# A change to a kernel

A Trainium2 kernel in Tile. Each change is traced through the code before it is run; then its result is given, and at the end why.

## The inputs

From the reference program:

~~~python
D_MODEL = 1024
BATCH = 1
SEQ = 1024
DEPTH = 2
GRID_W = 64
CTX_LEN = 256
N_EVEN = (DEPTH + 1) // 2
N_ODD = DEPTH // 2
EPS = 1e-6
ROPE_BASE = 10000.0
F32 = jnp.float32
S5_WIDTH = D_MODEL // 2
S5_GROUP = 16
S5_GROUPS = S5_WIDTH // S5_GROUP
S5_STATE = 64
MLA_HEADS = 8
MLA_NOPE = 64
MLA_ROPE = 32
MLA_V = 64
MLA_Q_RANK = D_MODEL // 4
MLA_KV_RANK = D_MODEL // 8
ATT_BLOCK = 128
EVEN_SIZES = (S5_WIDTH, MLA_Q_RANK, MLA_KV_RANK, MLA_ROPE)
EVEN_IN = sum(EVEN_SIZES)
EVEN_MIX = S5_WIDTH + MLA_HEADS * MLA_V
RET_HEADS = 4
RET_DK = 128
RET_DV = 128
RET_CHUNK = 128
RET_QK = RET_HEADS * RET_DK
RET_VW = RET_HEADS * RET_DV
RET_DECAY_OFFSETS = (0.0, 0.5)
HG_HEADS = 4
HG_DK = 128
HG_DV = 128
HG_CHUNK = 64
HG_QK = HG_HEADS * HG_DK
HG_VW = HG_HEADS * HG_DV
ODD_SIZES = (RET_QK, RET_QK, RET_VW, RET_VW, HG_QK, HG_QK, HG_QK, HG_VW, HG_VW)
ODD_IN = sum(ODD_SIZES)
ODD_MIX = RET_VW + HG_VW
D_FF = -(-8 * D_MODEL // (3 * 256)) * 256
~~~

The reference program's inputs, by name, type and shape:

~~~text
x: float32 [1, 1024, 1024]
c: float32 [1, 1024]
ctx: float32 [1, 256, 1024]
c_ctx: float32 [1024]
w_mod: float32 [2, 1024, 6144]
b_mod: float32 [2, 6144]
norm1_g: float32 [2, 1024]
norm2_g: float32 [2, 1024]
ffn_w1: float32 [2, 1024, 2816]
ffn_w3: float32 [2, 1024, 2816]
ffn_w2: float32 [2, 2816, 1024]
w_in_even: float32 [1, 1024, 928]
w_out_even: float32 [1, 1024, 1024]
s5_a_re: float32 [1, 2, 32, 64]
s5_a_im: float32 [1, 2, 32, 64]
s5_log_dt: float32 [1, 2, 32]
s5_b_re: float32 [1, 2, 32, 64, 16]
s5_b_im: float32 [1, 2, 32, 64, 16]
s5_c_re: float32 [1, 2, 32, 16, 64]
s5_c_im: float32 [1, 2, 32, 16, 64]
s5_d: float32 [1, 512]
s5_w_glu: float32 [1, 512, 512]
mla_q_norm: float32 [1, 256]
mla_w_uq: float32 [1, 256, 768]
mla_kv_norm: float32 [1, 128]
mla_w_ukv: float32 [1, 128, 1024]
w_in_odd: float32 [1, 1024, 4608]
w_out_odd: float32 [1, 1024, 1024]
ret_gn: float32 [1, 512]
hg_lb_logits: float32 [2, 512]
hg_gn: float32 [1, 512]
final_norm: float32 [1024]
~~~

## The kernel

This version passes the check below. Parts that the changes do not touch are left out, as marked.

~~~python
import itertools
import math
import types
import concourse.bass as bass
import concourse.tile as tile
from concourse import mybir
F32 = mybir.dt.float32
F32R = mybir.dt.float32r
I32 = mybir.dt.int32
AF = mybir.ActivationFunctionType
ALU = mybir.AluOpType
AX = mybir.AxisListType
PSUM = bass.MemoryType.PSUM
DRAM = bass.MemoryType.DRAM
P = 128
D = 1024
KT = D // P
CTX = 256
LAT = 1024
T = CTX + LAT
KS = 1
GROUP = 2000
DFF = 2816
NF = DFF // P
EPS = 1e-6
SEGS = ((0, 256, 1), (256, 512, 0), (768, 512, 0))
# ... lines 27 to 29 left out
NCH = T // 8
def build(tc, a):
    nc = tc.nc
    V, S, G, PE, Q = nc.vector, nc.scalar, nc.gpsimd, nc.tensor, nc.sync
    SC = 96.0 ** -0.5
    def tt(e, out, in0, in1, op):
        return e.tensor_tensor(out=out, in0=in0, in1=in1, op=op)
    def stt(out, in0, scalar, in1, op0, op1):
        return V.scalar_tensor_tensor(out=out, in0=in0, scalar=scalar, in1=in1, op0=op0, op1=op1)
    con = tc.alloc_tile_pool(name="con", bufs=1)
    big = tc.alloc_tile_pool(name="big", bufs=1)
    xpool = [None]
    def xa_tile(shape, dt, name):
        if xpool[0] is not None:
            xpool[0].release()
        xpool[0] = tc.alloc_tile_pool(name="xa_" + name, bufs=1, side="right", reuse_waits="tile")
        return xpool[0].tile(shape, dt, name=name)
    dram = tc.alloc_tile_pool(name="dram", bufs=1, space=DRAM)
    ident = con.tile([P, P], F32, name="ident")
    Q.dma_start(out=ident, in_=a["ident"])
    cols = con.tile([P, 64], F32, name="cols")
    Q.dma_start(out=cols, in_=a["cols"])
# ... lines 52 to 60 left out
    Q.dma_start(out=bmod, in_=a["bmod"])
    mod = con.tile([P, 2, 6, 2, KT], F32, name="mod")
# ... lines 63 to 68 left out
    Q.dma_start(out=cin, in_=a["cin"])
    cst = con.tile([P, KT, 32], F32, name="cst")
    V.memset(cst, 0.0)
    S.activation(out=cst[:, :, 0:2], in_=cin, func=AF.Silu)
# ... lines 73 to 76 left out
    S.activation(out=lb[:, 1:3], in_=lb[:, 1:3], func=AF.Exp)
    tt(V, lb[:, 2], lb[:, 1], lb[:, 2], ALU.add)
    V.reciprocal(out=lb[:, 2], in_=lb[:, 2])
    tt(V, lb[:, 0], lb[:, 1], lb[:, 2], ALU.mult)
    V.tensor_scalar(out=lb[:, 1], in0=lb[:, 0], scalar1=-1.0, scalar2=1.0, op0=ALU.mult, op1=ALU.add)
    def mod_done(l, part, ps, pp):
        sb = con.tile([P, 256], F32, name="modsb", tag="msb")
        S.copy(out=sb, in_=ps)
# ... lines 85 to 95 left out
        ps = []
        for k in range(KT):
            def step(split=False, k=k):
                if not ps:
                    ps.append(pp.tile([P, 256], F32, name="psmod", tag="mod", bufs=1))
                w = next(wp)
                Q.dma_start(out=w, in_=a["w_mod"][l, k * P:(k + 1) * P, part * D:part * D + D])
                def mm():
                    for j in range(4):
                        PE.matmul(ps[0][32 * j:32 * j + 32, :], cst[:, k, :], w[:, j * 256:(j + 1) * 256],
                                  start=(k == 0), stop=(k == KT - 1), tile_position=(0, 32 * j))
                    if k == KT - 1:
                        mod_done(l, part, ps[0], pp)
                if split:
                    return mm
                mm()
            yield step
    def mod_groups(l, raw, pp):
        for part in range(6):
# ... lines 115 to 132 left out
    def rsqrt(out, src, n, scale=1.0):
        v = con.tile([P, 8], F32, name="rsv", tag="rsv", bufs=2)[:, :n]
        V.tensor_scalar(out=v, in0=src, scalar1=scale, scalar2=EPS, op0=ALU.mult, op1=ALU.add)
        tt(G, out, v, nhalf[:, :n], ALU.pow)
    def rstd_col(acc, n, width, pp, tag="aux", bufs=1):
# ... lines 138 to 141 left out
        rs = con.tile([P, 4], F32, name="rs", tag="rs", bufs=3)[:, :n // P]
        rsqrt(rs, pc[:, 0:2 * (n // P):2], n // P)
        return rs
    def rstd_bc(rs, n, pp, tag="aux", bufs=1):
        pr = pp.tile([P, 512], F32, name="prow", tag=tag, bufs=bufs)
# ... lines 147 to 151 left out
    def split(e_hi, hi, lo, src):
        if e_hi is S:
            S.copy(out=hi, in_=src)
        else:
            e_hi.tensor_copy(out=hi, in_=src)
        tt(V, lo, src, hi.bitcast(F32), ALU.subtract)
    def norm_parts(x, pr, l, ps_, pa, hi, lo, wp, seg, tag="sq", bufs=3, width=512):
        t0, n, m = seg
        tms = {}
        def part(i, k):
            sh = mod[:, l, ps_, m, k:k + 1]
            h, g = hi[:, k, t0:t0 + n], lo[:, k, t0:t0 + n]
            if i == 0:
                tms[k] = wp.tile([P, width], F32, name="tm", tag=tag, bufs=bufs)[:, :n]
                stt(tms[k], x[:, k, t0:t0 + n], mod[:, l, pa, m, k:k + 1], pr, ALU.mult, ALU.mult)
                return
            tm = tms[k]
            if i == 1 and k % 2:
                S.activation(out=tm, in_=tm, func=AF.Identity, bias=sh)
                S.copy(out=h, in_=tm)
            elif i == 1:
                S.activation(out=h, in_=tm, func=AF.Identity, bias=sh)
            elif k % 2:
                tt(G, g, tm, h.bitcast(F32), ALU.subtract)
            else:
                stt(g, tm, sh, h.bitcast(F32), ALU.add, ALU.subtract)
        return part
    def norm_apply(x, pr, l, ps_, pa, hi, lo, wp, seg, tag="sq", bufs=2, width=512):
        part = norm_parts(x, pr, l, ps_, pa, hi, lo, wp, seg, tag, bufs, width)
# ... lines 181 to 187 left out
        PE.matmul(ps, wh, xh, start=start, stop=False)
        PE.matmul(ps, wh, xl, start=False, stop=False)
        PE.matmul(ps, wl, xh, start=False, stop=stop)
# ... lines 191 to 193 left out
        return V.tensor_scalar(out=out, in0=in0, scalar1=s1, scalar2=s2, op0=op0, op1=op1)
# ... lines 195 to 220 left out
        are, aim = prm[:, 0], prm[:, 1]
        dt, w1, w2, w3, mag = [new() for _ in range(5)]
# ... lines 223 to 228 left out
        k, r, r2, sn, cs = [new() for _ in range(5)]
# ... lines 230 to 252 left out
        V.reciprocal(out=den, in_=den)
# ... lines 254 to 275 left out
        V.tensor_copy(out=L12[:, 1, 1], in_=pwi[:, 8])
# ... lines 277 to 318 left out
        Q.dma_start(out=m_d[:, d, :, g0:g0 + 4].rearrange("p i g j k -> p i (g j k)"), in_=bm)
# ... lines 320 to 345 left out
        Q.dma_start(out=dk, in_=a["s5_mask"])
# ... lines 347 to 363 left out
    pp = tc.alloc_tile_pool(name="p1", bufs=1, reuse_waits="tile", space=PSUM)
    wp = tc.alloc_tile_pool(name="w1", bufs=1, reuse_waits="tile")
    prm = sa.tile([P, 3, 32], F32, name="prm")
    Q.dma_start(out=prm, in_=a["s5_a"])
# ... lines 368 to 375 left out
        t0, n, m = seg
        Q.dma_start(out=x[:, :, t0:t0 + n], in_=a["xT"][:, :, t0:t0 + n])
    early = wp.tile([P, 5120], F32, name="early", tag="early")
    ring = itertools.cycle([early[:, D * i:D * i + D] for i in range(4)])
    us = itertools.cycle([early[:, 4096 + 512 * i:4608 + 512 * i] for i in range(2)])
    def wev(src, raws=None):
        wh = wp.tile([P, KT, P], F32R, name="wh", tag="wh", bufs=3)
        wl = wp.tile([P, KT, P], F32R, name="wl", tag="wl", bufs=3)
# ... lines 384 to 386 left out
        for i, raw in enumerate(raws):
# ... lines 388 to 394 left out
    def wev_all(src, raws=None):
# ... lines 396 to 399 left out
        def __init__(self, seg):
            self.seg, self.k = seg, 0
            self.acc = xpool[0].tile([P, 512], F32, name="acc", bufs=2)
        def step(self, n):
            t0, w, m = self.seg
            for k in range(self.k, self.k + n):
                src = x[:, k, t0:t0 + w]
                if k == 0:
                    S.activation(out=self.acc[:, :w], in_=src, func=AF.Square)
                else:
                    sq = xpool[0].tile([P, 512], F32, name="sq", bufs=3)
                    S.activation(out=sq[:, :w], in_=src, func=AF.Square)
                    tt(V, self.acc[:, :w], self.acc[:, :w], sq[:, :w], ALU.add)
            self.k += n
        def col(self):
            return rstd_col(self.acc, self.seg[1], 0, pp, "pt")
    def mm_k(ps, w, seg, k):
        t0, n, m = seg
        mm3(ps, w[0][:, k, :], w[1][:, k, :], hh[:, k, t0:t0 + n], hl[:, k, t0:t0 + n], k == 0, k == KT - 1)
    def proj_mm(w, seg):
        ps = pp.tile([P, 512], F32, name="psmm", tag="mm", bufs=3)[:, :seg[1]]
# ... lines 421 to 424 left out
        t0, n, m = seg
        uS = next(us)[:, :n].rearrange("p (s n) -> p s n", s=8)
        S.copy(out=uS.rearrange("p s n -> p n s")[:, :, ::-1], in_=ps.rearrange("p (n s) -> p n s", s=8))
        Q.dma_start(out=u_d[:, i, :, t0 // 8:(t0 + n) // 8].rearrange("s c n -> c s n"), in_=uS)
# ... lines 429 to 431 left out
        for _ in range(n):
# ... lines 433 to 436 left out
        for _ in range(n):
# ... lines 438 to 441 left out
        t0, n, m = seg
# ... lines 443 to 447 left out
        rs = None
# ... lines 449 to 468 left out
        return rs, [(i, ps[i], seg) for i in range(3)]
    with tc.manual_schedule():
        load_x(SEGS[0])
        st = [Stats(seg) for seg in SEGS[:2]]
        st[0].step(8)
        m1, m0 = [list(mod_steps(0, part, ring, pp)) for part in (1, 0)]
        for step in m1[:3]:
            step()
        rs = st[0].col()
        for step in m1[3:6]:
            step()
        pr = rstd_bc(rs, CTX, pp)
        s5p = s5_powers(sa)
        next(s5p)
        for step in m1[6:]:
            step()
        for step in m0[:7]:
# ... lines 486 to 495 left out
        Q.dma_start(out=bcb[:, :, 0:512], in_=a["s5_bc"][:, 0:2].rearrange("p f g k -> p f (g k)"))
        Q.dma_start(out=bcc[:, :, 0:512], in_=a["s5_bc"][:, 2:4].rearrange("p f g k -> p f (g k)"))
# ... lines 498 to 506 left out
        rs, prev = three(w, SEGS[0], pr, [], st[1].col, after0)
        fl(2)
        st.append(Stats(SEGS[2]))
        pr = rstd_bc(rs, 512, pp)
        fm(2)
        rs, prev = three(w, SEGS[1], pr, prev, st[2].col, lambda k: st[2].step(2 if k == 0 else 1 if k < 7 else 0))
        pr = rstd_bc(rs, 512, pp)
        fm(4)
        _, prev = three(w, SEGS[2], pr, prev, None, lambda k: None)
# ... lines 516 to 529 left out
        for _ in range(n):
# ... lines 531 to 533 left out
    def raw():
        return sb.tile([P, KT, P], F32, name="wraw", tag="raw", bufs=3)
# ... lines 536 to 543 left out
        Q.dma_start(out=ug[16 * s:16 * s + 16], in_=u_d[s].rearrange("t (g k) n -> k (t g) n", k=16))
    Q.dma_start(out=ug_d, in_=ug)
    s5q(2)
    def lat_norm(seg):
        t0, n, m = seg
# ... lines 549 to 561 left out
    ws = [wev_all(a["w_even"][4 + i], [raw()]) for i in range(3)]
    for si, seg in enumerate(SEGS):
# ... lines 564 to 569 left out
    Q.dma_start(out=rope, in_=a["rope_m"])
    wkr = wp.tile([P, KT, 2, 64], F32R, name="wkr", tag="wh", bufs=3)
    rw = raw()[:, :, 0:64]
    Q.dma_start(out=rw, in_=a["w_kr"])
    split(S, wkr[:, :, 0], wkr[:, :, 1], rw)
    for (t0, n, m) in SEGS:
        ps = pp.tile([P, 512], F32, name="psmm", tag="mm", bufs=3)
# ... lines 577 to 583 left out
        S.copy(out=kt2[0:64, :n], in_=ps[64:128, :n])
# ... lines 585 to 590 left out
        S.copy(out=kt2[0:32, :n].bitcast(F32R), in_=kt1[0:32, :n])
        tt(V, kt1[0:32, :n], kt1[0:32, :n], kt2[0:32, :n], ALU.subtract)
        Q.dma_start(out=kr_d[0, :, tsl], in_=kt2[0:32, :n])
        Q.dma_start(out=kr_d[1, :, tsl], in_=kt1[0:32, :n])
# ... lines 595 to 599 left out
    for (src, th, tl) in ((a["w_uk"], ukh, ukl), (a["w_uv"], uvh, uvl)):
        rw = t512("wraw")
        Q.dma_start(out=rw, in_=src.rearrange("p h c -> p (h c)"))
# ... lines 603 to 608 left out
        Q.dma_start(out=ml[:, :gn], in_=min_d[:, d, g0:g0 + gn])
# ... lines 610 to 621 left out
    for j, (t0, n, m) in enumerate(SEGS):
# ... lines 623 to 628 left out
    Q.dma_start(out=wq, in_=a["w_uqr"])
# ... lines 630 to 632 left out
        for (t0, n, m) in SEGS:
# ... lines 634 to 662 left out
    def attention(wp, pp):
# ... lines 664 to 672 left out
        wx = [wp.tile([P, D], F32R, name=f"wx{i}") for i in range(4)]
# ... lines 674 to 722 left out
            B.st = wp.tile([P, 4, 4], F32, name="st", bufs=3)
# ... lines 724 to 774 left out
            of = wp.tile([P, 512], F32, name="of", bufs=2)
# ... lines 776 to 841 left out
            pr = pp.tile([P, 512], F32, name="pr", tag="S", bufs=4)[:, :P]
# ... lines 843 to 850 left out
        def y_gelu(i):
            yg.append(wp.tile([P, T], F32, name="yg", tag="pt", bufs=8))
            S.activation(out=yg[i].rearrange("p (n t) -> p t n", t=8), in_=ys[i], func=AF.Gelu_apprx_tanh)
        def y_split(i):
            tag, n = (("kb", 4), ("pt", 8))[i // 2]
            yh.append(wp.tile([P, T], F32R, name="yh", tag=tag, bufs=n))
            yl.append(wp.tile([P, T], F32R, name="yl", tag=tag, bufs=n))
            V.tensor_copy(out=yh[i], in_=yg[i])
            tt(G if i % 2 else V, yl[i], yg[i], yh[i].bitcast(F32), ALU.subtract)
        last = [[(m_unit, 15, "S", 4), (y_load, 2), (y_load, 3), (o_load, 0, 1, 2)], [(r_unit, 3, 4), (y_gelu, 0)],
# ... lines 861 to 866 left out
        slots = [(None, [(q_unit, 0, 1)])]
# ... lines 868 to 888 left out
        slots = slots[::-1]
        n = 0
        while slots or cq or px or pc or pd:
# ... lines 892 to 896 left out
            pair = cq.pop(0) if cq and (n > 5) else None
# ... lines 898 to 946 left out
        return yg, yh, yl, wx, [wp.tile([P, w], F32, name=n, bufs=2)[:, :512] for n, w in (("of", 512), ("mo", 576))]
# ... lines 948 to 955 left out
    flat = []
    with tc.manual_schedule():
        yg, yh, yl, wx, sgs = attention(wp, pp)
# ... lines 959 to 965 left out
    xpool[0] = tc.alloc_tile_pool(name="nrm", bufs=1, side="right", reuse_waits="tile")
# ... lines 967 to 974 left out
    for i in range(4):
# ... lines 976 to 980 left out
        raw = wp.tile([P, 4, P], F32, name="wgr", tag="t2k", bufs=6)
        Q.dma_start(out=raw, in_=a["w_glu"][i])
        wh = wp.tile([P, 4, P], F32R, name="wgh", tag="t2k", bufs=6)
        wl = wp.tile([P, 4, P], F32R, name="wgl", tag="t2k", bufs=6)
# ... lines 985 to 995 left out
    pre = []
    for t0, n, m in HSEGS[0]:
        pre.append(pp.tile([P, 512], F32, name="pso", tag="S", bufs=4))
# ... lines 999 to 1003 left out
    def wunit(src, rp=None):
        raw = rp.tile([P, KT, P], F32, name="fraw", bufs=4) if rp else ww.tile([P, KT, P], F32, name="wraw", tag="wr", bufs=2)
        Q.dma_start(out=raw, in_=src)
        wh = ww.tile([P, KT, P], F32R, name="wh", tag="wh", bufs=2)
        wl = ww.tile([P, KT, P], F32R, name="wl", tag="wl", bufs=2)
# ... lines 1009 to 1013 left out
    class Acc:
        def __init__(self, pool, segs, pre=""):
            self.acc = [pool.tile([P, n], F32, name=f"acc{pre}{i}") for i, (t0, n, m) in enumerate(segs)]
            self.segs, self.rs = segs, [None] * len(segs)
        def add(self, i, xd, d, pool, e=G):
            t0, n, m = self.segs[i]
            src, acc = xd[:, t0:t0 + n], self.acc[i]
            if d == 0:
                S.activation(out=acc, in_=src, func=AF.Square)
            else:
                sq = pool.tile([P, XW], F32, name="sq", tag="pu", bufs=PUB)[:, :n]
                S.activation(out=sq, in_=src, func=AF.Square)
                tt(e, acc, acc, sq, ALU.add)
        def col(self, i, pp):
            self.rs[i] = rstd_col(self.acc[i], self.segs[i][1], 0, pp)
        def bc(self, i, pp):
            return rstd_bc(self.rs[i], self.segs[i][1], pp)
    MIXK = (4, 5, 6, 7, 0, 1, 2, 3)
    def out_proj(l, x, load, w, hi, lo, segs, acc, pool, pp, order, pre=(), late=None, rp=None, save=None):
        ws = [None] * len(pre)
        for d in range(KT):
            done = d < len(pre)
            while len(ws) < min(d + 2, KT):
                ws.append(wunit(w[len(ws)], rp if len(ws) > len(pre) + 1 else None))
            if not done:
                wh, wl = ws[d]
# ... lines 1040 to 1054 left out
    def prep(l, ps_, pa, x, acc, segs, save, pp):
        for i, (t0, n, m) in enumerate(segs):
# ... lines 1057 to 1059 left out
            pr = acc.bc(i, pp)
# ... lines 1061 to 1066 left out
    def combos(x, nh, ops, xs):
        b11, b12 = x[:, 0:4, 0:nh], x[:, 0:4, nh:2 * nh]
        b21, b22 = x[:, 4:8, 0:nh], x[:, 4:8, nh:2 * nh]
# ... lines 1070 to 1090 left out
    class Ffn:
        def __init__(self, l, nh, segs, ops, ring, pool, rpool, pp, fill=lambda raw: iter(())):
            self.l, self.nh, self.segs, self.ops, self.ring, self.pool, self.pp = l, nh, segs, ops, ring, pool, pp
            self.pend, self.rpool, self.tpool = None, rpool, pool
            self.fill = fill(self.raw)
            self.pre = [self.raws("ffn_w1", 0), self.raws("ffn_w3", 0)]
# ... lines 1097 to 1101 left out
        def raw(self, src):
            r = self.rpool.tile([P, KT, P], F32, name="fraw", bufs=4)
            Q.dma_start(out=r if len(src.shape) == 3 else r.rearrange("p k c -> p (k c)"), in_=src)
            return r
        def raws(self, n, j):
            return [self.raw(a[n][self.l, 2 * j + i]) for i in range(2)]
        def wset(self, n, j):
            r1, r2 = self.pre.pop(0) if self.pre else self.raws(n, j)
            a11, a12, a21, a22 = r1[:, 0:4], r1[:, 4:8], r2[:, 0:4], r2[:, 4:8]
            s = [self.pool.tile([P, 4, P], F32, name="fsum", bufs=2) for _ in range(2)]
            w = [self.wsplit(a11)]
            tt(G, s[0], a21, a22, ALU.add)
            w.append(self.wsplit(s[0]))
            tt(G, s[1], s[0], a11, ALU.subtract)
            w.append(self.wsplit(s[1]))
            tt(G, s[0], a12, s[1], ALU.subtract)
            w.append(self.wsplit(s[0]))
            tt(G, a21, a11, a21, ALU.subtract)
            w.append(self.wsplit(a21))
            w.append(self.wsplit(a12))
            w.append(self.wsplit(a22))
            return w
        def ps(self):
            return self.pp.tile([P, 512], F32, name="psf", tag="p", bufs=6)
        def tmp(self):
            return self.tpool.tile([P, XW], F32, name="pu", tag="pu", bufs=PUB)[:, :self.nh]
        def seven(self, w, o, done, order=range(7)):
            nh = self.nh
            A, B, C = [self.ps()[:, :nh] for _ in range(3)]
            def prod(ps, i, start):
                (wh, wl), (xh, xl) = w[i], self.ops[i]
                for k in range(4):
                    mm = [(wh, xh), (wh, xl), (wl, xh)]
                    for j, (u, v) in enumerate(mm):
                        PE.matmul(ps, u[:, k], v[:, k], start=start and k == 0 and j == 0, stop=(k == 3 and j == 2),
                                  skip_group_check=True)
            p1, p5, u2, u3 = [self.tmp() for _ in range(4)]
            def step(i):
                if i == 0:
                    prod(A, 0, True)
                    S.copy(out=p1, in_=A)
                elif i == 1:
                    prod(C, 1, True)
                    S.copy(out=p5, in_=C)
                elif i == 2:
                    prod(B, 2, True)
                    tt(V, u2, p1, B, ALU.add)
                elif i == 3:
                    prod(C, 3, False)
                    tt(V, o[0], u2, C, ALU.add)
                    done(1, o[0])
                elif i == 4:
                    prod(B, 4, False)
                    tt(V, u3, p1, B, ALU.add)
                    tt(G, o[2], u3, p5, ALU.add)
                    done(3, o[2])
                elif i == 5:
                    prod(A, 5, False)
                    done(0, A)
                else:
                    prod(B, 6, False)
                    tt(V, o[1], p1, B, ALU.add)
                    done(2, o[1])
            for i in order:
                step(i)
        def pair(self, j):
            nh = self.nh
            s = self.pool.tile([P, 4, nh], F32, name="s")
            c = self.pool.tile([P, 3, nh], F32, name="c")
            g = [self.pool.tile([P, 4, nh], F32R, name=n) for n in ("gh", "gl")]
            self.seven(self.wset("ffn_w1", j), [s[:, i] for i in (1, 2, 3)],
                       lambda i, v: S.activation(out=s[:, i], in_=v, func=AF.Silu))
            self.w2()
            if 0 < j < NF // 2 - 1:
                next(self.fill, None)
            def gate(i, v):
                tt(G if i and j < NF // 2 - 1 else V, s[:, i], s[:, i], v, ALU.mult)
                split(S, g[0][:, i], g[1][:, i], s[:, i])
            self.seven(self.wset("ffn_w3", j), [c[:, i] for i in range(3)], gate)
            g = [v.rearrange("p (f t) n -> p f (t n)", f=2) for v in g]
            self.pend = j, g
        def w2_load(self):
            j, g = self.pend
            r = [self.raw(a["ffn_w2"][self.l, (2 * j + i) * P:(2 * j + i + 1) * P]) for i in range(2)]
            return [[self.wsplit(r[i][:, 4 * h:4 * h + 4]) for i in range(2)] for h in range(2)]
        def w2_units(self, w, units):
            g, x = self.pend[1], self.x
            ps = [self.ps() for _ in units]
            for f in range(2):
                for u, (i, d) in enumerate(units):
                    t0, n, m = self.p_segs[i]
                    wh, wl = w[d // 4][f]
                    mm3(ps[u][:, :n], wh[:, d % 4], wl[:, d % 4], g[0][:, f, t0:t0 + n], g[1][:, f, t0:t0 + n],
                        f == 0, f == 1)
            for u, (i, d) in enumerate(units):
                t0, n, m = self.p_segs[i]
                xd = x[:, d, t0:t0 + n]
                stt(xd, ps[u][:, :n], mod[:, self.l, 5, m, d:d + 1], xd, ALU.mult, ALU.add)
        def w2(self, first=4):
            if self.pend:
                w = self.w2_load()
                us = [(i, d) for d in range(KT) for i in range(len(self.p_segs))]
                self.w2_units(w, us[:first])
                for u in us[first:]:
                    self.w2_units(w, [u])
            self.pend = None
        def run(self, p, x, mid):
            self.x, self.p_segs = x, self.segs[p]
# ... lines 1210 to 1215 stand in the diff
    def stats(acc, segs, x, pool):
        for d in range(0, KT, 2):
            for d in (d, d + 1):
                for i in range(len(segs)):
                    acc.add(i, x[:, d], d, pool)
            yield
    def mix2(*v):
        return [x for y in zip(*v) for x in y]
    XW, PUB = 384, 5
    x_d = dram.tile([P, KT, T], F32, name="x_d")
    xs_d = dram.tile([2, P, KT, HALF[0]], F32, name="xs_d")
    x = two(HALF[0], 2)
    wf = tc.alloc_tile_pool(name="w5", bufs=1, reuse_waits="tile")
    pp = tc.alloc_tile_pool(name="p5", bufs=1, reuse_waits="tile", space=PSUM)
    opx = wf.tile([P, 7680], F32R, name="opx")
    accs = [Acc(xpool[0], HSEGS[0])]
    fr = tc.alloc_tile_pool(name="fr", bufs=1, side="right", reuse_waits="tile")
    for _ in range(4):
        fr.tile([P, KT, P], F32, name="fraw", bufs=4)
    v = slots([(opx, 0, 7680), (flat[0], 0, 5120), (flat[1], 0, 5120)], 1280, 14)
    ops = [[v[2 * i + j].rearrange("p (k t) -> p k t", k=4) for j in range(2)] for i in range(7)]
    rs = mix2(*[slots([(f, 5120, 10240)], 1024, 5) for f in flat])
    ww = tc.alloc_tile_pool(name="ww", bufs=1, reuse_waits="tile")
    for p in range(2):
        if p:
            accs.append(Acc(xpool[0], HSEGS[p]))
# ... lines 1242 to 1247 left out
        out_proj(0, x[p], load, a["w_oe"], mh[p], ml[p], HSEGS[p], accs[p], ww, pp, OK, () if p else [pre])
        if p == 0:
            for _ in itertools.chain(prep(0, 3, 4, x[0], accs[0], HSEGS[0], xs_d[0], pp), combos(x[0], 320, ops, xs_d[0])):
# ... lines 1251 to 1253 left out
    f = Ffn(0, 320, HSEGS, ops, itertools.cycle(rs), wp, fr, pp,
            lambda raw: mod_groups(1, raw, pp))
    cb = combos(x[1], 320, ops, xs_d[1])
    f.run(0, x[0], itertools.chain([0], prep(0, 3, 4, x[1], accs[1], HSEGS[1], xs_d[1], pp), itertools.islice(cb, 1)))
    next(cb)
    f.w2()
    acc = Acc(xpool[0], HSEGS[0])
    f.run(1, x[1], itertools.chain(stats(acc, HSEGS[0], x[0], wp),
                                   prep(1, 0, 1, x[0], acc, HSEGS[0], x_d[:, :, 0:HALF[0]], pp)))
    hh, hl = halves(HALF[0])
    f.ring = iter(rs[6:])
    w2 = f.w2_load()
    for k in range(KT):
        S.copy(out=hh[0][:, k], in_=x[0][:, k])
        tt(G if k % 2 else V, hl[0][:, k], x[0][:, k], hh[0][:, k].bitcast(F32), ALU.subtract)
    acc = Acc(xpool[0], HSEGS[1])
    with tc.manual_schedule(engines={PE.engine}):
        for i, d in itertools.product(range(2), range(KT)):
            if i or d > 3:
                f.w2_units(w2, [(i, d)])
            elif d == 0:
                f.w2_units(w2, [(0, j) for j in range(4)])
            acc.add(i, x[1][:, d], d, wp, V if i else G)
            if i == 1 and d == 4:
                acc.col(0, pp)
        pr = acc.bc(0, pp)
    norm_apply(x[1], pr, 1, 0, 1, hh[1], hl[1], wp, HSEGS[1][0], "pu", PUB, XW)
# ... lines 1281 to 1285 left out
    ww = tc.alloc_tile_pool(name="ww", bufs=1, reuse_waits="tile")
    with tc.tile_pool(name="w6b", bufs=1, reuse_waits="tile") as wp, tc.tile_pool(name="p6b", bufs=2, reuse_waits="tile", space=PSUM) as pp:
# ... lines 1288 to 1298 left out
        def ev_copy(dst):
            return lambda ps, t0, n: S.copy(out=dst[:, t0 - CTX:t0 - CTX + n], in_=ps)
        def ev_silu(dst):
            return lambda ps, t0, n: S.activation(out=dst[:, t0 - CTX:t0 - CTX + n], in_=ps, func=AF.Silu)
        qr = wp.tile([P, LAT], F32, name="qr", bufs=2)
        sg = wp.tile([P, LAT], F32, name="sg", bufs=2)
        first = [(wunit(a["w_odd"][16]), ev_copy(qr)), (wunit(a["w_odd"][32]), ev_silu(sg))]
# ... lines 1306 to 1356 left out
        def tail(c0, on, gn, sg, tile_i, mix=None):
# ... lines 1358 to 1461 left out
        for h in range(4):
            def ev_rope(dst, sc):
                def ev(ps, t0, n):
# ... lines 1465 to 1469 left out
                    r2 = wp.tile([P, 512], F32, name="r2")
# ... lines 1471 to 1483 left out
            for d in range(2):
                tt(G if d else V, qs[:, d], qT.rearrange("p (c t) -> p c t", c=8),
# ... lines 1486 to 1496 left out
            if h == 3:
                flat = [big.tile([P, KT * T], F32R, name="mix", tag=t) for t in ("H1", "H0")]
# ... lines 1499 to 1501 left out
                pre = [pp.tile([P, 512], F32, name="pso", tag="mm", bufs=2) for _ in range(2)]
                def oproj(d, ks):
                    for k in ks:
                        mm3(pre[d], wo[d][0][:, k], wo[d][1][:, k], mh[0][:, k], ml[0][:, k],
                            k == MIXK[0], k == MIXK[-1])
                todo = list(MIXK[:-1])
                def hook():
                    ready = iter(todo[:])
                    for no, ns in ((0, 0), (0, 2), (1, 2), (1, 1), (1, 1), (1, 1)):
                        for _ in range(no):
                            k = todo.pop(0)
                            for d in range(2):
                                oproj(d, [k])
                        for k in itertools.islice(ready, ns):
                            mix_split(0, k)
                        yield
            def ret_po(c0):
# ... lines 1519 to 1532 left out
                for c in range(4):
                    V.tensor_scalar(out=on[:, c], in0=po[:, c], scalar1=mv[:, c, 0:1], scalar2=rr[:, c:c + 1],
                                    op0=ALU.subtract, op1=ALU.mult)
                return on
            if h < 3:
                for c0 in (0, 4):
                    tail(c0, ret_po(c0), retg[:, h:h + 1], sg, h)
                continue
            with tc.manual_schedule(engines={PE.engine}):
# ... lines 1542 to 1544 left out
                tail(0, on[0], retg[:, h:h + 1], sg, h, mix)
# ... lines 1546 to 1548 left out
                tail(4, on[1], retg[:, h:h + 1], sg, h, mix)
    XW, PUB = 512, 5
    LH = ((0, 512, 0),)
    xpool[0].release()
    hold = tc.alloc_tile_pool(name="hold", bufs=1, side="right", reuse_waits="tile")
    opx = hold.tile([P, 8192], F32R, name="opx")
    for _ in range(4):
        hold.tile([P, KT, P], F32, name="fraw", bufs=4)
    xpool[0] = tc.alloc_tile_pool(name="x8", bufs=1, side="right", reuse_waits="tile")
    x = [xpool[0].tile([P, KT, 512], F32, name=f"x{i}") for i in range(2)]
    wp = tc.alloc_tile_pool(name="w8", bufs=1, reuse_waits="tile")
    pp = tc.alloc_tile_pool(name="p8", bufs=1, reuse_waits="tile", space=PSUM)
    for tag in ("room", "aux"):
        pp.tile([P, 512], F32, name="room", tag=tag)
    part = lambda t, i: t[:, 2048 * i:2048 * i + 2048]
    pairs = [(part(opx, 0), part(opx, 1)), (part(flat[0], 0), part(flat[1], 0)), (part(flat[0], 1), part(flat[1], 1)),
             (part(flat[0], 4), part(flat[1], 4)), (part(flat[0], 2), part(flat[1], 2)), (part(opx, 2), part(opx, 3)),
             (part(flat[0], 3), part(flat[1], 3))]
    ops = [[v.rearrange("p (k t) -> p k t", k=4) for v in hl_] for hl_ in pairs]
    def mix_b():
        mix_load(1)
        for k in MIXK[:-1]:
            mix_split(1, k)
    kk = [slice(0, 2), slice(2, 4)]
    def cut(i, src):
        for k in kk:
            split(S, ops[i][0][:, k], ops[i][1][:, k], src[:, k])
# ... lines 1576 to 1607 stand in the diff
    cut(3, b22)
    sub(b12, b21, b12)
    cut(4, b11)
# ... lines 1611 to 1630 stand in the diff
    xo = xb.tile([P, KT, LAT], F32, name="xo")
    for t in range(2):
# ... lines 1633 to 1683 stand in the diff
            if k > 4:
                tt(G, xk, xk, prs, ALU.mult)
                S.activation(out=xk, in_=xk, func=AF.Copy, scale=fng[:, k:k + 1])
            else:
# ... lines 1688 to 1729 stand in the diff
    hold.release()
    finish(con, big, dram)
def finish(*pools):
    for p in reversed(pools):
        p.release()
def _rope(dim):
    import numpy as np
    rows = LAT // 64
    r, col = np.meshgrid(np.arange(rows, dtype=np.float32), np.arange(64, dtype=np.float32), indexing="ij")
    quarter = dim // 4
    inv = np.float32(10000.0) ** (-np.arange(quarter, dtype=np.float32) / np.float32(quarter))
    ang = np.concatenate([r.reshape(-1, 1) * inv, col.reshape(-1, 1) * inv], axis=-1).astype(np.float32)
    return np.cos(ang).T.astype(np.float32), np.sin(ang).T.astype(np.float32)
def _constants():
    import numpy as np
    f = np.float32
    c = {"ident": np.eye(P, dtype=f)}
    co, si = _rope(32)
    tab = np.zeros((P, 2, LAT), f)
    cc = np.repeat(co, 2, axis=0)
    ss = np.repeat(si, 2, axis=0)
    ss[0::2] *= -1
    tab[:, 0] = np.tile(cc, (4, 1))
    tab[:, 1] = np.tile(ss, (4, 1))
    c["rope_m"] = tab
    co, si = _rope(128)
    c["rope_r"] = np.ascontiguousarray(np.stack([np.concatenate([co, co]), np.concatenate([si, -si])], 1))
# ... lines 1757 to 1779 left out
def _lay(inp):
# ... lines 1781 to 1784 left out
    def units(w, M=P):
        K, N = w.shape
# ... lines 1787 to 1803 left out
    wr = np.stack([wq[..., 64:], wq[..., 64 + sw]], 3).reshape(2, P, 2, 4, 2, 32)
    o["w_uqr"] = wr.transpose(1, 2, 4, 0, 3, 5).reshape(P, 4, 2, P)
# ... lines 1806 to 1811 left out
    for n in ("ffn_w1", "ffn_w3"):
        o[n] = np.stack([units(w) for w in g[n]])
    o["ffn_w2"] = g["ffn_w2"]
# ... lines 1815 to 1842 left out
~~~

## The check

Each version is built for the chip and then run in the instruction-level simulator with its race detector on. The run must end, and the outputs must be finite and agree with the reference within bounds. A version can fail by a data race, a semaphore race, a deadlock, NaN or inf, wrong values, a read of memory that it has not written, or a refusal by the build. The simulator fills memory that was never written with NaN and refuses most reads of bytes that still belong to an earlier tile. Tile gives a tile its slot at its first write; tiles of one tag take their slots in the order in which the code first writes them, while other ready work may be reordered; a deadlock over slots is found when the kernel is built. The race detector takes semaphore waits and drains, with what follows from them, as order. Queue order serves between TensorE's matmuls and transposes, except in the row-tile case below; on another engine it does not order a compute instruction's write after an earlier compute instruction's read, whatever the distance. It also counts as data races, when nothing orders them, two engines on one PSUM bank and 32-partition quadrant, reads included; two matmuls from different row tiles of one tiling mode into one bank and quadrant; and two Pool instructions in which different Q7 cores both read or both write the same 16 partitions, the cores being counted from each operand's start partition. A wait on an engine's compute instruction covers its earlier compute instructions. Most reads of SBUF or PSUM bytes last written under another tensor's name are refused, padding included.

## Change 1, to the kernel above

~~~diff
--- before.py
+++ after.py
@@ -1210,6 +1210,164 @@
             for j in range(NF // 2):
                 self.pair(j)
                 next(mid, None)
+    class WSet:
+        def __init__(self, f, n, j):
+            self.f, self.s = f, []
+            self.r = f.pre.pop(0) if f.pre else [f.raw(a[n][f.l, 2 * j + i]) for i in range(2)]
+            self.w = {}
+        def get(self, i):
+            if i not in self.w:
+                r1, r2 = self.r
+                a11, a12, a21, a22 = r1[:, 0:4], r1[:, 4:8], r2[:, 0:4], r2[:, 4:8]
+                if i == 1:
+                    src = self.f.fsum()
+                    tt(G, src, a21, a22, ALU.add)
+                    self.s.append(src)
+                elif i == 2:
+                    src = self.f.fsum()
+                    tt(G, src, self.s[0], a11, ALU.subtract)
+                    self.s.append(src)
+                elif i == 3:
+                    src = self.s[0]
+                    tt(G, src, a12, self.s[1], ALU.subtract)
+                elif i == 4:
+                    src = a21
+                    tt(G, src, a11, a21, ALU.subtract)
+                else:
+                    src = {0: a11, 5: a12, 6: a22}[i]
+                o = next(self.f.ring)
+                o = [o[:, 512 * i:512 * i + 512].rearrange("p (k c) -> p k c", c=P) for i in range(2)]
+                split(S, o[0], o[1], src)
+                self.w[i] = o
+            return self.w[i]
+    class Gate:
+        def __init__(self, l, nh, ops, ring, raw):
+            self.l, self.nh, self.ops, self.ring, self.rawt = l, nh, ops, ring, raw
+            self.pre = []
+            self.pre = [[self.raw(a[n][l, i]) for i in range(2)] for n in ("ffn_w1", "ffn_w3")]
+        def pools(self, spool, tpool, pp):
+            self.spool, self.tpool, self.pp = spool, tpool, pp
+        def raw(self, src):
+            r = self.rawt()
+            Q.dma_start(out=r if len(src.shape) == 3 else r.rearrange("p k c -> p (k c)"), in_=src)
+            return r
+        def fsum(self):
+            return self.spool.tile([P, 4, P], F32, name="fsum", bufs=2)
+        def wset(self, n, j):
+            return WSet(self, n, j)
+        def seven(self, w, o, done):
+            nh, st = self.nh, {}
+            def ps(n):
+                if n not in st:
+                    st[n] = self.pp.tile([P, 512], F32, name="psf", tag="p", bufs=6)[:, :nh]
+                return st[n]
+            def tmp(n):
+                st[n] = self.tpool.tile([P, nh], F32, name="pu", bufs=3)
+                return st[n]
+            def prod(n, i, start):
+                (wh, wl), (xh, xl) = w.get(i), self.ops[i]
+                for k in range(4):
+                    for j, (u, v) in enumerate([(wh, xh), (wh, xl), (wl, xh)]):
+                        PE.matmul(ps(n), u[:, k], v[:, k], start=start and k == 0 and j == 0, stop=(k == 3 and j == 2),
+                                  skip_group_check=True)
+                return st[n]
+            def step(i):
+                if i == 0:
+                    v = prod("A", 0, True)
+                    S.copy(out=tmp("p1"), in_=v)
+                elif i == 1:
+                    v = prod("C", 1, True)
+                    S.copy(out=tmp("p5"), in_=v)
+                elif i == 2:
+                    tt(V, o[0], st["p1"], prod("B", 2, True), ALU.add)
+                elif i == 3:
+                    tt(V, o[0], o[0], prod("C", 3, False), ALU.add)
+                    done(1, o[0])
+                elif i == 4:
+                    tt(V, o[2], st["p1"], prod("B", 4, False), ALU.add)
+                    tt(G, o[2], o[2], st["p5"], ALU.add)
+                    done(3, o[2])
+                elif i == 5:
+                    done(0, prod("A", 5, False))
+                else:
+                    tt(V, o[1], st["p1"], prod("B", 6, False), ALU.add)
+                    done(2, o[1])
+            return step
+        def pair(self, j, store, head=None, mid=None):
+            nh = self.nh
+            s = self.tpool.tile([P, 4, nh], F32, name="s")
+            c = self.tpool.tile([P, 3, nh], F32, name="c")
+            e = self.tpool.tile([P, 2, nh], F32, name="e")
+            def gate(i, v):
+                b11, b12, b21, b22 = [s[:, n] for n in range(4)]
+                tt(V, s[:, i], s[:, i], v, ALU.mult)
+                if i == 3:
+                    store(3, b22)
+                    tt(G, e[:, 0], b22, b12, ALU.subtract)
+                    store(4, e[:, 0])
+                elif i == 0:
+                    store(0, b11)
+                    tt(G, b12, b12, b11, ALU.subtract)
+                    store(1, b12)
+                    tt(G, e[:, 1], e[:, 0], b11, ALU.add)
+                    store(2, e[:, 1])
+                elif i == 2:
+                    store(5, b21)
+                    tt(G, e[:, 0], b21, e[:, 1], ALU.subtract)
+                    store(6, e[:, 0])
+            def silu(i, v):
+                S.activation(out=s[:, i], in_=v, func=AF.Silu)
+            args = ([s[:, i] for i in (1, 2, 3)], silu), ([c[:, i] for i in range(3)], gate)
+            if head:
+                st = [self.seven(w, *v) for w, v in zip(head, args)]
+                for t in st:
+                    t(0)
+                    t(5)
+                for t in st:
+                    for i in (1, 2, 3, 4, 6):
+                        t(i)
+                return
+            for n, v in zip(("ffn_w1", "ffn_w3"), args):
+                w = self.wset(n, j)
+                for i in range(7):
+                    w.get(i)
+                t = self.seven(w, *v)
+                for i in range(7):
+                    t(i)
+                if mid and n == "ffn_w1":
+                    mid()
+    W2_ORDER = (0, 5, 1, 3, 2, 4, 6)
+    def w2_op(l, i, j, raw, fsum, slot, t_d):
+        wh, wl = slot[:, 0:512], slot[:, 512:1024]
+        w = a["ffn_w2"][l, 2 * j * P:(2 * j + 2) * P].rearrange("(f p) c -> p f c", p=P)
+        if i == 2:
+            Q.dma_start(out=wl.bitcast(F32), in_=t_d[1, j])
+            split(S, wh, wl, wl.bitcast(F32))
+            return wh, wl
+        r = raw().rearrange("p (f k) c -> p f (k c)", f=2)
+        if i in (0, 5, 6):
+            q, c = {0: (0, 0), 5: (1, 0), 6: (1, 512)}[i]
+            Q.dma_start(out=r[:, 0], in_=w[:, q, c:c + 512])
+            src = r[:, 0]
+        elif i == 1:
+            src = fsum()
+            Q.dma_start(out=r, in_=w[:, :, 512:])
+            tt(G, src, r[:, 0], r[:, 1], ALU.add)
+            Q.dma_start(out=t_d[0, j], in_=src)
+        elif i == 4:
+            src = fsum()
+            Q.dma_start(out=r.rearrange("p f c -> p (f c)"), in_=w[:, 0])
+            tt(G, src, r[:, 0], r[:, 1], ALU.subtract)
+        else:
+            src, s = raw().rearrange("p (f k) c -> p f (k c)", f=2)[:, 0], fsum()
+            Q.dma_start(out=r[:, 1], in_=t_d[0, j])
+            Q.dma_start(out=r[:, 0], in_=w[:, 0, 0:512])
+            Q.dma_start(out=src, in_=w[:, 1, 0:512])
+            tt(G, s, r[:, 1], r[:, 0], ALU.subtract)
+            Q.dma_start(out=t_d[1, j], in_=s)
+            tt(G, src, src, s, ALU.subtract)
+        split(S, wh, wl, src)
+        return wh, wl
     def slots(parts, n, c):
         v = [t[:, i:i + n] for t, t0, t1 in parts for i in range(t0, t1 - n + 1, n)]
         return v[:c]
@@ -1576,32 +1734,45 @@
     def sub(out, in0, in1):
         for e, k in zip((V, G), kk):
             tt(e, out[:, k], in0[:, k], in1[:, k], ALU.subtract)
-    def normed(p, acc):
-        acc.col(0, pp)
-        pr = acc.bc(0, pp)
-        for k in range(KT):
+    def normed(p, pr, ks):
+        for k in ks:
             h = x[p][:, k]
             stt(h, h, mod[:, 1, 4, 0, k:k + 1], pr, ALU.mult, ALU.mult)
             S.activation(out=h, in_=h, func=AF.Identity, bias=mod[:, 1, 3, 0, k:k + 1])
     b11, b12, b21, b22 = x[0][:, 0:4], x[1][:, 0:4], x[0][:, 4:8], x[1][:, 4:8]
+    g_d = dram.tile([7, NF // 2, P, 512], F32, name="g_d")
+    fraw = lambda: hold.tile([P, KT, P], F32, name="fraw", bufs=4)
+    slots8 = []
+    first = [part(flat[i], 4)[:, c:c + 1024] for i in range(2) for c in (0, 1024)]
+    f = Gate(1, 512, ops, itertools.chain(first, (v for v in iter(lambda: next(slots8[0]), None))), fraw)
     for p in range(2):
         acc = Acc(hold, LH)
         out_proj(1, x[p], lambda d: Q.dma_start(out=x[p][:, d], in_=x_d[:, d, 512 * p:512 * p + 512]),
                  a["w_oo"], mh[p], ml[p], LH, acc, wp, pp, MIXK, () if p else [[v] for v in pre], None if p else mix_b, hold,
                  lambda d: Q.dma_start(out=xs_d[p, :, d, 0:512], in_=x[p][:, d]))
         if p == 0:
-            normed(0, acc)
+            acc.col(0, pp)
+            normed(0, acc.bc(0, pp), range(KT))
             cut(0, b11)
             cut(5, b21)
+    w1, w3 = [f.wset(n, 0) for n in ("ffn_w1", "ffn_w3")]
+    for w in (w1, w3):
+        for i in (0, 5):
+            w.get(i)
     wp.release()
     ww.release()
     wr = tc.alloc_tile_pool(name="wr8", bufs=1, reuse_waits="tile")
-    ring = wr.tile([P, 8192], F32R, name="ring")
+    ring = [wr.tile([P, 1024], F32R, name=f"ring{i}") for i in range(8)]
     for _ in range(2):
         wr.tile([P, 4, P], F32, name="fsum", bufs=2)
-    normed(1, acc)
+    slots8.append(itertools.cycle(ring))
+    f.pools(wr, wr, pp)
+    acc.col(0, pp)
+    pr = acc.bc(0, pp)
+    normed(1, pr, range(4))
     sub(b12, b12, b11)
     cut(1, b12)
+    normed(1, pr, range(4, KT))
     sub(b12, b22, b12)
     cut(2, b12)
     sub(b11, b12, b11)
@@ -1611,20 +1782,9 @@
     cut(6, b12)
     xpool[0].release()
     f8 = tc.alloc_tile_pool(name="f8", bufs=1, side="right", reuse_waits="tile")
-    ring2 = f8.tile([P, 2048], F32R, name="ring2")
-    g_d = dram.tile([NF // 2, P, 4, 512], F32, name="g_d")
-    f = Ffn(1, 512, None, ops, itertools.cycle(slots([(ring, 0, 8192), (ring2, 0, 2048)], 1024, 10)), wr, hold, pp)
-    f.tpool = f8
+    f.pools(wr, f8, pp)
     for j in range(NF // 2):
-        s = f8.tile([P, 4, 512], F32, name="s")
-        c = f8.tile([P, 3, 512], F32, name="c")
-        f.seven(f.wset("ffn_w1", j), [s[:, i] for i in (1, 2, 3)],
-                lambda i, v: S.activation(out=s[:, i], in_=v, func=AF.Silu), (0, 5, 1, 2, 3, 4, 6) if j == 0 else range(7))
-        def gate(i, v):
-            tt(V, s[:, i], s[:, i], v, ALU.mult)
-            if i in (0, 2):
-                Q.dma_start(out=g_d[j, :, i:i + 2], in_=s[:, i:i + 2])
-        f.seven(f.wset("ffn_w3", j), [c[:, i] for i in range(3)], gate)
+        f.pair(j, lambda i, v: Q.dma_start(out=g_d[i, j], in_=v), (w1, w3) if j == 0 else None)
     f8.release()
     pp.release()
     xb = tc.alloc_tile_pool(name="xb", bufs=1, side="right", reuse_waits="tile")
@@ -1633,51 +1793,37 @@
         Q.dma_start(out=xo[:, :, 512 * t:512 * t + 512], in_=xs_d[t, :, :, 0:512])
     pp = tc.alloc_tile_pool(name="p9", bufs=1, reuse_waits="tile", space=PSUM)
     bank = lambda: pp.tile([P, 512], F32, name="pso", tag="o", bufs=8)
-    wslots = itertools.cycle([part(ring, i) for i in (2, 3, 0)])
-    gslots = itertools.cycle([v for hl_ in pairs for v in hl_] + [part(ring, 1)])
-    NG = 15
-    held = {}
-    def g_load(fi):
-        r = f.raw(g_d[fi // 2, :, 2 * (fi % 2):2 * (fi % 2) + 2])
-        v = next(gslots)
-        h, l = v[:, 0:1024], v[:, 1024:2048]
-        split(S, h, l, r.rearrange("p k c -> p (k c)"))
-        held[fi] = h, l
-    def w_load(f0, grp):
-        r = hold.tile([P, KT, P], F32, name="fraw", bufs=4).rearrange("p k c -> p (k c)").rearrange("p (f c) -> p f c", f=2)
-        Q.dma_start(out=r, in_=a["ffn_w2"][1, f0 * P:(f0 + 2) * P, 512 * grp:512 * grp + 512].rearrange("(f p) c -> p f c", p=P))
-        v = next(wslots)
-        wh, wl = [v[:, 1024 * i:1024 * i + 1024].rearrange("p (f c) -> p f c", f=2) for i in range(2)]
-        split(S, wh, wl, r)
-        return wh, wl
-    def mms(ps, w, fi, d, t0, n, first, last):
-        wh, wl = [v[:, fi % 2, P * d:P * d + P] for v in w]
-        h, l = [v[:, t0:t0 + n] for v in held[fi]]
-        c = t0 % 512
-        o = ps[:, c:c + n]
+    xslots = itertools.cycle([v[:, c:c + 1024] for hl_ in pairs for v in hl_ for c in (0, 1024)])
+    fsum = lambda: wr.tile([P, 4, P], F32, name="fsum", bufs=2).rearrange("p k c -> p (k c)")
+    def x_op(i, j):
+        v = next(xslots)
+        h, l = v[:, 0:512], v[:, 512:1024]
+        Q.dma_start(out=l.bitcast(F32), in_=g_d[i, j])
+        split(S, h, l, l.bitcast(F32))
+        return h, l
+    def mms(o, w, xx, b, t0, n, first, last):
+        (wh, wl), (h, l) = [v[:, P * b:P * b + P] for v in w], [v[:, t0:t0 + n] for v in xx]
         PE.matmul(o, wh, h, start=first, stop=False, skip_group_check=True)
         PE.matmul(o, wh, l, start=False, stop=False, skip_group_check=True)
         PE.matmul(o, wl, h, start=False, stop=last, skip_group_check=True)
     accs = [hold.tile([P, 512], F32, name=n) for n in ("acc0", "sum1")]
-    SEG = ((0, 512), (512, 256), (768, 256))
-    def out_add(ps, d, si, e):
-        t0, n = SEG[si]
+    def put(o, d, t0, n):
         xk = xo[:, d, t0:t0 + n]
-        stt(xk, ps[:, t0 % 512:t0 % 512 + n], mod[:, 1, 5, 0, d:d + 1], xk, ALU.mult, ALU.add)
+        stt(xk, o, mod[:, 1, 5, 0, d:d + 1], xk, ALU.mult, ALU.add)
+    def stat(d, t0, n, e=G):
+        xk = xo[:, d, t0:t0 + n]
         acc = accs[t0 // 512][:, t0 % 512:t0 % 512 + n]
         if d == 0:
             S.activation(out=acc, in_=xk, func=AF.Square)
         else:
-            sq = wr.tile([P, 4, P], F32, name="fsum", bufs=2).rearrange("p k c -> p (k c)")[:, :n]
+            sq = fsum()[:, :n]
             S.activation(out=sq, in_=xk, func=AF.Square)
             tt(e, acc, acc, sq, ALU.add)
-    def col(si):
-        t0, n = SEG[si]
+    def col(t0, n):
         return rstd_col(accs[t0 // 512][:, t0 % 512:t0 % 512 + n], n, 0, pp, "o", 8)
-    def scale(si, rs):
-        t0, n = SEG[si]
+    def scale(t0, n, rs):
         pr = rstd_bc(rs, n, pp, "o", 8)
-        prs = wr.tile([P, 4, P], F32, name="fsum", bufs=2).rearrange("p k c -> p (k c)")[:, :n]
+        prs = fsum()[:, :n]
         S.copy(out=prs, in_=pr)
         for k in (5, 0, 6, 1, 7, 2, 3, 4):
             xk = xo[:, k, t0:t0 + n]
@@ -1688,42 +1834,40 @@
                 stt(xk, xk, fng[:, k:k + 1], pr, ALU.mult, ALU.mult)
         for k in range(0, KT, 2):
             Q.dma_start(out=a["out"][:, k:k + 2, t0:t0 + n], in_=xo[:, k:k + 2, t0:t0 + n])
-    order1 = list(range(NF))
-    order2 = list(range(NF - NG + 1, NF)) + list(range(NF - NG + 1))
+    NJ, NT = NF // 2, 3
+    t_d = dram.tile([2, NJ, P, 512], F32, name="t_d")
+    DEST = {0: (1, 2, 3), 5: (0,), 1: (3,), 3: (1,), 2: (1,), 4: (3,), 6: (2,)}
+    DONE = {5: (0, 0), 2: (0, 512), 4: (4, 512)}
     with tc.manual_schedule(engines={PE.engine}):
-        ps = [bank() for _ in range(8)]
-        for n_, fi in enumerate(order1):
-            if fi % 2 == 0:
-                w = w_load(fi, 0)
-            g_load(fi)
-            for b in range(8):
-                mms(ps[b], w, fi, b % 4, 512 * (b // 4), 512, n_ == 0, n_ == NF - 1)
-        for b in range(8):
-            for si in ((0,) if b < 4 else (1, 2)):
-                out_add(ps[b], b % 4, si, G)
-        ps = [bank() for _ in range(8)]
-        tail = order2[-4:]
-        ws = {}
-        for n_, fi in enumerate(order2):
-            if fi % 2 == 0:
-                ws[fi] = ws[fi + 1] = w_load(fi, 1)
-            if fi <= NF - NG:
-                g_load(fi)
-            if fi in tail:
-                continue
-            for b in range(8):
-                mms(ps[b], ws[fi], fi, b % 4, 512 * (b // 4), 512, n_ == 0, False)
-        rs = None
-        for si, (t0, n) in enumerate(SEG):
-            for d in range(4):
-                for fi in tail:
-                    mms(ps[d + 4 * (t0 // 512)], ws[fi], fi, d, t0, n, False, fi == tail[-1])
-                out_add(ps[d + 4 * (t0 // 512)], 4 + d, si, V if si == 2 else G)
-                if si and d == 1:
-                    rs = col(si - 1)
-                if si and d == 3:
-                    scale(si - 1, rs)
-        scale(2, col(2))
+        for i in W2_ORDER:
+            if i in (0, 1, 2):
+                ps = [bank() for _ in range(4)]
+            new, end = i in (0, 1, 2), i in (5, 3, 6)
+            wx = [None] * NJ
+            for j in range(NJ):
+                wx[j] = w2_op(1, i, j, fraw, fsum, next(slots8[0]), t_d), x_op(i, j)
+                if j < NJ - NT:
+                    for b in range(4):
+                        mms(ps[b], *wx[j], b, 0, 512, new and j == 0, False)
+                if i == 6 and j == 1:
+                    rs = col(512, 512)
+                if i == 6 and j == 3:
+                    scale(512, 512, rs)
+            for t0, n in ((0, 256), (256, 256)) if i == 6 else ((0, 512),):
+                for b in range(4):
+                    for j in range(NJ - NT, NJ):
+                        mms(ps[b][:, t0:t0 + n], *wx[j], b, t0, n, False, end and j == NJ - 1)
+                    for u in DEST[i]:
+                        put(ps[b][:, t0:t0 + n], 4 * (u // 2) + b, 512 * (u % 2) + t0, n)
+                    if i in DONE:
+                        stat(DONE[i][0] + b, DONE[i][1], 512)
+                    if i == 6:
+                        stat(4 + b, t0, n, V if t0 else G)
+                        if t0 and b == 1:
+                            rs = col(0, 256)
+                        if t0 and b == 3:
+                            scale(0, 256, rs)
+        scale(256, 256, col(256, 256))
     pp.release()
     xb.release()
     wr.release()
~~~

### Trace

1. The diff, hunk by hunk.
 - Hunk 1 adds `WSet` (lazy weight operands, tag `fsum`, slots from `f.ring`), `Gate` (with `pre` loads in its constructor, tags `psf`/`p`, `pu`, `s`, `c`, `e`), `W2_ORDER` and `w2_op` (tags `fraw` and `fsum`, DRAM `t_d`).
 - Hunk 2 splits `normed`, moves `g_d` forward in a new shape, builds `f = Gate(...)` before the two `out_proj` calls, takes weight operands 0 and 5 early into `first` slots, and replaces the one `ring` tile by eight of 1024 columns.
 - Hunk 3 drops `ring2` and runs `f.pair`, with `head=(w1, w3)` at j=0.
 - Hunk 4 replaces the helpers for the second product by `x_op`, `mms`, `put`, `stat`, `col`, `scale`.
 - Hunk 5 runs seven products over NJ=11 pairs with `DEST` and `DONE`.

2. Algebra of the new product. With A rows the two output halves and contraction split into even and odd feature blocks, `gate` stores 3: b22, 4: b22-b12, 0: b11, 1: b12-b11, 2: (b22-b12)+b11, 5: b21, 6: b21 minus operand 2. The weight side gives 0: a11, 1: a21+a22, 2: operand 1 minus a11, 3: a12 minus operand 2, 4: a11-a21, 5: a12, 6: a22. `DEST` 0:(1,2,3) counts the first bank content into C12, C21, C22. Bank set one then gains operand 5 and goes to C11, which is p0+p5. Set two holds p1, put to C22, then p1+p3 to C12. Set three holds p2 to C12, p2+p4 to C22, p2+p4+p6 to C21.
 But C12 needs p0+p2+p1+p3, and C22 needs p0+p2+p4+p1. These are met. C21 is p0+p2+p4+p6, also met. The signs agree.

3. Order in `w2_op`. The order is 0, 5, 1, 3, 2, 4, 6. Operand 1 writes `t_d[0, j]`, operand 3 reads it and writes `t_d[1, j]`, and operand 2 reads that. With s = (a21+a22)-a11 as operand 2, `src` = a12 - s is operand 3. Every `t_d` read has an earlier writer under the same name.

4. Operand legality. `tt(V, s[:, i], s[:, i], v, ...)` takes one PSUM input. `tt(V, o[0], o[0], prod(...))` takes one too. The Pool calls of `WSet`, `Gate` and `w2_op` take only `s`, `e`, `c`, `pu` and weights, and those of `stat` and `scale` take `acc`, `sq`, `xo` and `prs`, all SBUF. The Trainium skill's PSUM page bars Pool from PSUM and limits VectorE to one PSUM tensor input; both hold.

5. Who owns the `fraw` slots? `hold` has tag `fraw` with `bufs=4`. The reservation `for _ in range(4): hold.tile(... "fraw", bufs=4)` writes nothing, so it takes no slot. Now `f = Gate(...)` is reached before `for p in range(2)`. Its constructor runs `self.pre = [[self.raw(a[n][l, i]) for i in range(2)] for n in ("ffn_w1", "ffn_w3")]`. Each `raw` calls `self.rawt()` and issues `Q.dma_start(out=r...)`. That is four first writes: all four slots are taken.

6. Who needs a fifth? `out_proj` gets `hold` as `rp`. In p=0 `pre` has two entries, so `ws` starts with length 2. At d=1 unit 2 uses `ww`, at d=2 unit 3 uses `ww`, at d=3 unit 4 satisfies `len(ws) > len(pre) + 1` (4 > 3) and calls `rp.tile([P, KT, P], F32, name="fraw", bufs=4)`, then writes it by DMA. Units 4 to 7 in p=0 and 2 to 7 in p=1 follow, ten tiles. The first of them is the fifth `fraw` and needs one of the four preloads to be released.

7. When are the preloads released? Each waits for its last reader. `w1.get(0)` and `w1.get(5)` run after both `out_proj` calls in code but could move ahead, since their slots lie in `flat`. They are not the last readers. At j=0 the head runs `w.get(1)`, `get(2)`, `get(3)`, `get(4)`, `get(6)` inside `prod`. `get(2)` reads a11 of the first tile, `get(3)` its a12, `get(4)` its a11 again; `get(1)`, `get(4)` and `get(6)` read the second. The same holds for `w3`.

8. Can those late readers run early? `get(1)` writes `self.f.fsum()`, a tile of `wr`, and `split` writes `ring0`. Pool `wr8` is opened after `wp.release()` and `ww.release()`, over their bytes. `ww` holds `wr`, `wh`, `wl` twice each at 4 KiB: 24 KiB. `ring0` to `ring5` cover that range. The five `pu` buffers of `wp`, at 2 KiB, come after it, and `fsum` starts 32 KiB in, which meets the last of them if nothing precedes `pu`. Independently of that, `get(6)` of `w1` splits into ring slot 4 over `ww`, over a `wl` buffer that holds `out_proj` weights until its last units at p=1. `get(2)` subtracts from the first sum and is likewise traced into `wr`.

9. The cycle, closed. Unit 4 of `out_proj` p=0 waits for a `fraw` slot; the slot waits for `get(2)`..`get(6)`; these wait for bytes of `ww` and `wp`; those bytes wait for later `out_proj` units, which need the raw of unit 4 and its successors. Tag order forbids serving the preload tiles after. For the first tile alone, could the `fsum` writes miss every live `wp` byte? Even then, one freed slot is not enough: ten raws must pass, and the tiles read by `get(6)` stay pinned. Unit 4 might start, but slots of one tag would still depend on the order of releases, and `w3`'s `fsum` tiles reuse the two buffers after `w1`'s operands. With the overlap of step 8 no slot frees at all.

10. A second place: the head order. It calls `t(0)` and `t(5)` on both. For w3, `t(5)` calls `gate(0, A)`, which does `tt(G, b12, b12, b11, ALU.subtract)` and reads `e[:, 0]`. Neither `s[:, 1]` nor `e[:, 0]` has been written, since `silu(1)` comes in step 3 and `e[:, 0]` in `gate(3)`. `f8` lies over released `x`. That is an unwritten read on every schedule, if the run gets that far.

11. A third: `first` is `part(flat[i], 4)`, and `pairs[3]` is the same 2048 columns of both tiles. `cut(3, b22)` overwrites the early weights 0 and 5 before `pair` uses them. Values would be wrong.

12. Ranking. The slot cycle of steps 5 to 9 is found while the kernel is built, before any simulated read. The unwritten read of step 10 is next, then the wrong weights. The forecast is a deadlock over the `fraw` slots, with the unwritten read as the alternative.

Verdict before the run: it deadlocks (chance of passing: 2 in 100).

### Result

The version deadlocked.

~~~text
DeadlockException: Deadlock detected!
Tile fraw_24170 (needed by I-24171, InstDMACopy from kernel.py::1006) is waiting for a slot of tag 'fraw' (without tag= or offset=, a tile's tag is its name) of pool 'hold' (bufs=4); all of that tag's slots are held by fraw_24087, fraw_24089, fraw_24091, fraw_24093.
If the tiles on a line above must be live at the same time, raise bufs= for their tag or give some of them another tag.
  line 1982, in kernel: with tile.TileContext(nc, schedule_with_timeline_sim=True) as tc:
~~~

## Trying a fix

Steps 5 to 9 found this: the four holders, fraw_24087 to fraw_24093, are the preloads of `Gate(...)`; fraw_24170, written by the DMA at line 1006 in `wunit`, is the fifth. The preloads must follow both `out_proj` calls. Steps 10 and 11 name two further faults, mended too.

~~~diff
--- before.py
+++ after.py
@@ -1302,9 +1302,11 @@
                 b11, b12, b21, b22 = [s[:, n] for n in range(4)]
                 tt(V, s[:, i], s[:, i], v, ALU.mult)
+                if head and i == 0:
+                    return
                 if i == 3:
                     store(3, b22)
                     tt(G, e[:, 0], b22, b12, ALU.subtract)
                     store(4, e[:, 0])
-                elif i == 0:
+                if i == (3 if head else 0):
                     store(0, b11)
                     tt(G, b12, b12, b11, ALU.subtract)
@@ -1744,6 +1746,4 @@
     fraw = lambda: hold.tile([P, KT, P], F32, name="fraw", bufs=4)
     slots8 = []
-    first = [part(flat[i], 4)[:, c:c + 1024] for i in range(2) for c in (0, 1024)]
-    f = Gate(1, 512, ops, itertools.chain(first, (v for v in iter(lambda: next(slots8[0]), None))), fraw)
     for p in range(2):
         acc = Acc(hold, LH)
@@ -1756,8 +1756,6 @@
             cut(0, b11)
             cut(5, b21)
+    f = Gate(1, 512, ops, (next(slots8[0]) for _ in itertools.count()), fraw)
     w1, w3 = [f.wset(n, 0) for n in ("ffn_w1", "ffn_w3")]
-    for w in (w1, w3):
-        for i in (0, 5):
-            w.get(i)
     wp.release()
     ww.release()
@@ -1768,4 +1766,7 @@
     slots8.append(itertools.cycle(ring))
     f.pools(wr, wr, pp)
+    for w in (w1, w3):
+        for i in (0, 5):
+            w.get(i)
     acc.col(0, pp)
     pr = acc.bc(0, pp)
~~~

The ten `out_proj` raws now precede the four preloads, so no slot waits on a later pool. The early weights take four of the eight `ring` slots and miss operand 3. In the head, `gate(0)` only multiplies, and its differences follow `gate(3)`, when `b12` and `e[:, 0]` are written. No space is added. The risk is the untried second product, which reads PSUM banks within open groups, and left-out lines around the pools. Chance of passing: 77 in 100.

The patched version passed the check.

The run confirms that the build finishes and that the whole patch passes the check; the patched version was not run on a chip. The slot cycle is cured: the preloads now wait for slots that earlier `wunit` raws have used, as they did before the change. Moving the preloads is one cure and not the only one: the message also names more buffers or another tag, and neither was tried. Given up are the preloads' early start and the first splits in `flat` before `wr8` opens. No run tested alone the move to `ring` or the `gate` edits, so the faults of steps 10 and 11 rest on the code.

## Why change 1 failed

The rule that decides is that a tile takes its slot at its first write, in code order within a tag. It comes from the description of the check. A tile that holds a slot keeps it until its last use is done, and here, by the order of the pools in the code, the preloads' last readers need bytes that only the waiting `out_proj` can give up. Before the change, `Ffn` was built after both `out_proj` calls, so its four loads came last.

On a chip. The build stops while the instructions are being ordered, so no program exists and nothing reaches a chip.

The trace in hindsight. The forecast was right. Steps 5 to 7 decided it. Step 9 has one false aside: it says that one freed slot would not be enough because ten raws must pass. Each raw of `wunit` is only staging for its `wh` and `wl`, so the ten could pass one after another through a single free slot; the deadlock needs all four preloads to stay held. The count of ten later raws holds: four at p=0 and six at p=1.

Step 8 rested on an assumed placement of `wr8` over `ww` and `wp`, whose remaining contents are left out. The message settles that no slot was freed, but not by which bytes.

Steps 10 and 11 were never reached by the failing build. The code supports both: `gate(0, ...)` would read `s[:, 1]` and `e[:, 0]` unwritten, and `cut(3, b22)` would overwrite `first`. The patched version mends both and passes, but no run had either fault without the slot cycle, so no message confirms them.

To carry over. When a change moves preloads ahead of code that draws on the same tag, count the first writes against `bufs` in code order. Then check whether the last reader of each preload needs memory that only the waiting code can free.
